# A change to a kernel

A Trainium2 kernel in Tile. Each change is traced through the code before it is run; then its result is given, and at the end why.

## The inputs

From the reference program:

~~~python
D_MODEL = 1024
BATCH = 1
SEQ = 512
DEPTH = 2
DEC_BATCH = 8
DEC_SEQ = 8
PAST_LEN = 4096
PAGE_SIZE = 128
N_MIXERS = 2
N_HGRN = (DEPTH + 1) // 2
N_S5 = DEPTH // 2
HG_HEAD_DIM = 128
HG_HEADS = D_MODEL // HG_HEAD_DIM
HG_QK_SCALE = HG_HEAD_DIM ** -0.5
CHUNK = 16
S5_GROUP = 16
S5_GROUPS = D_MODEL // S5_GROUP
S5_STATE = 64
D_FF = -(-8 * D_MODEL // (3 * 256)) * 256
PLE_DIM = 256
ALPHA = (2 * DEPTH) ** 0.25
BETA = (8 * DEPTH) ** -0.25
LN_EPS = 1e-5
RMS_EPS = 1e-6
kernel_name = 'hgrn2_s5_hybrid_decoder_step'
~~~

The reference program's inputs, by name, type and shape:

~~~text
x_prompt: float32 [1, 512, 1024]
x_sample: float32 [8, 8, 1024]
state_hgrn: float32 [1, 8, 8, 128, 128]
state_s5_re: float32 [1, 8, 64, 64]
state_s5_im: float32 [1, 8, 64, 64]
p_prompt: float32 [2, 1, 512, 256]
p_sample: float32 [2, 8, 8, 256]
hg_w_in: float32 [1, 1024, 4096]
hg_lower_bounds: float32 [1, 1024]
hg_gnorm_w: float32 [1, 128]
hg_w_out: float32 [1, 1024, 1024]
s5_a_re: float32 [1, 64, 64]
s5_a_im: float32 [1, 64, 64]
s5_b_re: float32 [1, 64, 64, 16]
s5_b_im: float32 [1, 64, 64, 16]
s5_c_re: float32 [1, 64, 16, 64]
s5_c_im: float32 [1, 64, 16, 64]
s5_d: float32 [1, 1024]
s5_log_step: float32 [1, 64]
s5_w_glu: float32 [1, 1024, 2048]
ln_mix_w: float32 [2, 1024]
ln_mix_b: float32 [2, 1024]
ffn_w_gate_up: float32 [2, 1024, 5632]
ffn_w_down: float32 [2, 2816, 1024]
ln_ffn_w: float32 [2, 1024]
ln_ffn_b: float32 [2, 1024]
ple_w_proj: float32 [2, 256, 1024]
ple_w_gate: float32 [2, 1024, 1024]
ple_norm_w: float32 [2, 1024]
~~~

## The kernel

This version passes the check below. Parts that the changes do not touch are left out, as marked.

~~~python
import math
from contextlib import ExitStack, contextmanager
import concourse.bass as bass
import concourse.tile as tile
from concourse import mybir
from concourse._compat import with_exitstack
FP32 = mybir.dt.float32
FP32R = mybir.dt.float32r
BF16 = mybir.dt.bfloat16
U32 = mybir.dt.uint32
ACT = mybir.ActivationFunctionType
OP = mybir.AluOpType
D = 1024
KD = D // 128
T = 576
NB = 288
NP = 512
H = 8
DFF = 2816
NF = DFF // 128
CHUNKS = [list(range(0, 8)), list(range(8, 16)), list(range(16, 22))]
ALPHA = 4.0 ** 0.25
QK = 128 ** -0.5
LN_EPS = 1e-5
RMS_EPS = 1e-6
NG = 64
BLOCKS = [[(0, 224), (512, 576)], [(224, 512)]]
KA = 28
R_W = 5
R_RAW = 2
LOAD_MM = 10
SPLIT_MM = 5
LOAD_S5 = 30
REST_MM = 6
W0 = 2
GW = (3, 10)
SEGS = [(0, 0, 288), (1, 0, 288)]
LAST_AT = [0, 1, 2] + list(range(8, 27))
ZY = (2, 2)
SY = (6, 8)
SPLIT_S5 = 14
SCAN_AT = ([2, 4, 10, 16, 20, 26, 30, 34, 38, 42]+list(range(44,60,2))+[60, 64, 68, 78], [2, 4, 6, 9, 12, 15, 17, 19, 21, 23]+list(range(24,32))+[32, 35, 39, 43])
QWAIT = 5
SIDE = 1
OCT = 7
ZFIRST = 4
LNEXP = "natural_log_exp_and_others"
def weight_order():
    o = []
    for h in range(H):
        if h % 2 == 0:
            for k in range(KD):
                for c in range(2):
                    o.append(("hg_w_in", 0, k, 2 * D + h * 128 + c * 128))
        for part in (1, 0, 3):
            for k in range(KD):
                o.append(("hg_w_in", 0, k, part * D + h * 128))
    for m in range(KD):
        for k in range(KD):
            o.append(("hg_w_out", 0, k, m * 128))
    for i in range(2):
        if i == 1:
            for m in range(KD):
                for part in range(2):
                    for k in range(KD):
                        o.append(("s5_w_glu", 0, k, part * D + m * 128))
        for kind, c, f in ffn_order():
            if kind == "up":
                for part in range(2):
                    for k in range(KD):
                        o.append(("ffn_w_gate_up", i, k, part * DFF + f * 128))
            else:
                for m in range(KD):
                    for k in CHUNKS[c]:
                        o.append(("ffn_w_down", i, k, m * 128))
        if i == 0:
            o += ple_proj_order(0)
        for m in range(KD):
            for k in range(KD):
                o.append(("ple_w_gate", i, k, m * 128))
        if i == 0:
            o += ple_proj_order(1)
    return o
def ple_proj_order(i):
    return [("ple_w_proj", i, k, m * 128) for m in range(KD) for k in range(2)]
def ffn_order():
    out = []
    for c, fs in enumerate(CHUNKS):
        for j, f in enumerate(fs):
            out.append(("up", c, f))
            if j == 0 and c:
                out.append(("down", c - 1, None))
    out.append(("down", len(CHUNKS) - 1, None))
    return out
N_SLOTS = len(weight_order()) // 8
@with_exitstack
def hybrid_decoder_kernel(ctx: ExitStack, tc: tile.TileContext, a: dict):
    nc = tc.nc
    ctx.enter_context(tc.manual_schedule())
    const = ctx.enter_context(tc.tile_pool(name="const", bufs=1))
    xp = ctx.enter_context(tc.tile_pool(name="xp", bufs=1))
    wp = ctx.enter_context(tc.tile_pool(name="wp", bufs=1))
    psum = ctx.enter_context(tc.tile_pool(name="psum", bufs=1, space=bass.MemoryType.PSUM))
    def bank(tag, bufs):
        return psum.tile([128, 512], FP32, tag=tag, name=tag, bufs=bufs)
    def mm_bank():
        return bank("mm", 4)
    def tr_bank():
        return bank("tr", 2)
    cst = const.tile([128, 352], FP32, name="cst")
# ... lines 111 to 114 left out
    vec = const.tile([128, 11, KD], FP32, name="vec")
    eps = const.tile([128, 4], FP32, name="eps")
# ... lines 117 to 120 left out
    EPS_LN, EPS_RMS, ONE, ZERO = (eps[:, i:i + 1] for i in range(4))
    ones = {}
    for n in (128, 512, 1024):
        ones[n] = const.tile([128, 128], FP32, name=f"ones{n}")
        nc.vector.memset(ones[n], 1.0 / n)
    sgn = const.tile([128, 2], FP32, name="sgn")
# ... lines 127 to 130 left out
    SGN, NSG = sgn[:, 0:1], sgn[:, 1:2]
    xf_t = xp.tile([128, KD * T], FP32, name="xf")
    xf = xf_t.rearrange("p (b k c) -> p b k c", b=2, k=KD)
    xfh = xf_t.rearrange("p (k c) -> p k c", k=KD)
    XH, XL = {}, {}
    def block_tiles(kind, dtype, tiles, blk):
        tiles[blk] = XS[0].tile([128, KD, NB], dtype, tag=f"{kind}{blk}", name=f"{kind}{blk}")
        return tiles[blk]
    XS = []
    def act(out, in_, func, bias=None, scale=1.0):
        nc.scalar.activation(out, in_, func, bias=ZERO if bias is None else bias, scale=scale)
    def copy(out, in_):
        nc.scalar.activation(out, in_, ACT.Copy)
    def tt(out, x, y, op, eng=None):
        (eng or nc.vector).tensor_tensor(out, x, y, op=op)
    def stt(out, x, s, y, op0, op1):
        nc.vector.scalar_tensor_tensor(out, x, s, y, op0=op0, op1=op1)
    def f32(ap):
        return ap.bitcast(FP32)
# ... lines 150 to 154 left out
    def w_dma():
        i = st["dma"]
        if i >= N_SLOTS:
            return
        st["dma"] += 1
        raw_t[i] = wp.tile([128, 1024], FP32, tag="wraw", name="wraw", bufs=R_RAW)
        st["queue"].dma_start(raw_t[i], a["w"][i])
        loaded[i] = st["t"]
    def w_conv(force=False):
# ... lines 164 to 174 left out
        pool, _, bufs, _ = rings[n]
# ... lines 176 to 179 left out
        hi_t[i] = pool.tile([128, 1024], FP32R, tag="whi" + n, name="whi", bufs=bufs)
        lo_t[i] = pool.tile([128, 1024], FP32R, tag="wlo" + n, name="wlo", bufs=bufs)
# ... lines 182 to 184 left out
    def w_rest():
        i = rests.pop(0)[1]
        tt(lo_t[i], raw_t.pop(i), f32(hi_t[i]), OP.subtract, st["lo"])
        w_dma()
    def passed(n):
        st["t"] += n
        if rests and rests[0][0] <= st["t"]:
            w_rest()
        w_conv()
    @contextmanager
    def more_weights(bufs, limit):
        with tc.tile_pool(name="wx", bufs=bufs) as pool:
            rings["ext"] = [pool, bufs, bufs, limit]
            yield
            assert pos["freed"] >= limit
            del rings["ext"]
    pos = {"i": 0, "freed": 0}
    def take(n):
        p = pos["i"]
        pos["i"] += n
        return p
    def w_ap(p, width=128):
        s, o = divmod(p, 8)
        while s not in hi_t:
            if st["conv"] not in raw_t:
                w_rest()
            w_conv(True)
        while rests and rests[0][1] <= s:
            w_rest()
        return hi_t[s][:, o * 128:o * 128 + width], lo_t[s][:, o * 128:o * 128 + width]
    def free_to(p):
        while (pos["freed"] + 1) * 8 <= p:
            n = owner.pop(pos["freed"])
            pos["freed"] += 1
            rings[n][1] += 1
    def mm3(out, whi, wlo, rhi, rlo, start, stop):
        nc.tensor.matmul(out, whi, rhi, start=start, stop=False)
        nc.tensor.matmul(out, whi, rlo, start=False, stop=False)
        nc.tensor.matmul(out, wlo, rhi, start=False, stop=stop)
        passed(1)
    def unit(out, p, ks, rh, rl, blk, first=True, last=True):
        n = len(ks)
        for j, k in enumerate(ks):
            hi, lo = w_ap(p + j)
            mm3(out, hi, lo, rh(k, blk), rl(k, blk), first and j == 0, last and j == n - 1)
            yield
    later, tails, slow = [], {}, []
    def after(n, blk, fn):
        later.append([n, blk, fn])
    def tick():
        for it in list(later):
            it[0] -= 1
            if it[0] <= 0:
                later.remove(it)
                it[2]()
        for b in list(tails):
            step(tails[b])
    def settle(blk):
        for it in list(later):
            if it[1] == blk:
                later.remove(it)
                it[2]()
        if blk in tails:
            run(tails.pop(blk))
    def go(g):
        for n, _ in enumerate(g):
            if n % 2:
                tick()
    def run(g):
        for _ in g:
            pass
    def step(g, n=1):
        for _ in range(n):
            if next(g, StopIteration) is StopIteration:
                return False
        return True
    def cols(blk):
        return slice(blk * NB, blk * NB + NB)
    def x_hi(k, blk):
        return XH[blk][:, k, :]
    def x_lo(k, blk):
        return XL[blk][:, k, :]
    class LayerNorm:
        def __init__(self, pool, blk, w, b, permute):
            self.pool, self.blk, self.w, self.b, self.permute = pool, blk, w, b, permute
            self.cs = None
        def t(self, tag, bufs=2):
            return self.pool.tile([128, NB], FP32, tag=tag, name=tag, bufs=bufs)
        def y(self, m):
            return xf[:, self.blk, m, :]
        def added(self, m):
            if m == 1:
                self.s4 = self.t("ln_s4")
                tt(self.s4, self.y(0), self.y(1), OP.add)
            elif 1 < m < 4:
                tt(self.s4, self.s4, self.y(m), OP.add)
            elif m == 4:
                self.s = self.t("ln_s")
                tt(self.s, self.s4, self.y(m), OP.add, nc.gpsimd)
            elif m > 4:
                tt(self.s, self.s, self.y(m), OP.add, nc.gpsimd)
            self.n = m + 1
            if m == 3:
                after(SY[self.blk], self.blk, self.start)
        def start(self):
            tails[self.blk] = self.tail()
            step(tails[self.blk])
        def tail(self):
            ps = bank("o", 1)
            nc.tensor.matmul(ps[:, :NB], ones[512], self.s4, start=True, stop=True)
            cs = self.t("ln_c")
            copy(cs, ps[:, :NB])
            yield
            q = self.t("ln_q")
            sq = None
            for m in range(KD):
                while self.n <= m:
                    yield
                tt(self.y(m), self.y(m), cs, OP.subtract)
                if sq is not None:
                    tt(q, q, sq, OP.add)
                sq = self.t("ln_sq") if m else None
                act(sq if m else q, self.y(m), ACT.Square)
                yield
            tt(q, q, sq, OP.add)
            yield
            yield
            ps = tr_bank()
            nc.tensor.matmul(ps[:, :NB], ones[1024], self.s, start=True, stop=True)
            ps2 = tr_bank()
            nc.tensor.matmul(ps2[:, :NB], ones[1024], q, start=True, stop=True)
            nc.scalar.preload_act_table_set(LNEXP)
            yield
            md, u = cs, q
            tt(md, ps[:, :NB], cs, OP.subtract)
            act(u, md, ACT.Square)
            tt(u, ps2[:, :NB], u, OP.subtract)
            act(u, u, ACT.Ln, bias=EPS_LN)
            act(u, u, ACT.Exp, scale=-0.5)
            yield
            yield
            tt(md, md, u, OP.mult)
            z = {}
            for m in range(KD + 1):
                if m < KD:
                    z[m] = self.t("ln_z")
                    tt(z[m], self.y(m), u, OP.mult)
                    tt(z[m], z[m], md, OP.subtract)
                if m:
                    self.rest(m - 1)
                if m < KD:
                    zi, yo = z.pop(m), self.y(m)
                    if self.permute:
                        zi = zi.rearrange("p (k s) -> p s k", s=8)
                        yo = yo.rearrange("p (s k) -> p s k", s=8)
                    act(yo, zi, ACT.Identity, bias=vec[:, self.b, m:m + 1], scale=vec[:, self.w, m:m + 1])
                    copy(XH[self.blk][:, m, :], self.y(m))
                for _ in range(ZY[self.blk]):
                    yield
        def rest(self, m):
            hi = XH[self.blk][:, m, :]
            tt(XL[self.blk][:, m, :], self.y(m), f32(hi), OP.subtract, nc.gpsimd if m % 2 else None)
    def hgrn():
        es = ExitStack()
        hp = es.enter_context(tc.tile_pool(name="hp", bufs=1))
# ... lines 350 to 352 left out
        for l in (16, 32, 64, 128):
            segm[l] = hp.tile([128, T], BF16, name=f"seg{l}")
            nc.gpsimd.memset(segm[l], 1.0)
            nc.gpsimd.memset(segm[l][:, 0:NP:l], 0.0)
            nc.gpsimd.memset(segm[l][:, NP:T:8], 0.0)
        att_sb, ats_sb = [], []
        for i in range(2):
            t1 = hp.tile([128, 4, 128], FP32, name=f"att{i}")
            nc.gpsimd.memset(t1, 0.0)
            att_sb.append(t1)
            t2 = hp.tile([128, 64], FP32, name=f"ats{i}")
            nc.gpsimd.memset(t2, 0.0)
            ats_sb.append(t2)
        lbt = hp.tile([128, 5, KD], FP32, name="lbt")
        tt(lbt[:, 0], vec[:, 0], vec[:, 0], OP.max)
        tt(lbt[:, 0], vec[:, 0], lbt[:, 0], OP.subtract)
        act(lbt[:, 0], lbt[:, 0], ACT.Exp)
        nc.vector.reciprocal(lbt[:, 1], lbt[:, 0])
        tt(lbt[:, 2], lbt[:, 0], lbt[:, 1], OP.mult)
        tt(lbt[:, 3], lbt[:, 2], lbt[:, 2], OP.subtract)
        lb = lbt[:, 3]
        def t576(tag, bufs=1):
            return hp.tile([128, T], FP32, tag=tag, name=tag, bufs=bufs)
        V = {}
        hd = {}
        sides = []
        def two_units(p, ks=range(KD)):
            pss = []
            for blk in range(2):
                ps = mm_bank()
                pss.append(ps)
                yield from unit(ps[:, :NB], p, list(ks), lambda k, b: xhih[:, k, cols(b)],
                                lambda k, b: xloh[:, k, cols(b)], blk)
            free_to(p + 8)
            hd["ps"] = pss
        def proj(h):
            if h % 2 == 0:
                p = take(16)
                V[h // 2] = hp.tile([128, 5, 256], FP32, tag="V", name="V", bufs=2)
# ... lines 392 to 407 left out
        def eight(x):
            return x.rearrange("p (n l) -> p n l", l=8)
        def pairs(x, l):
            v = x[:, :NP].rearrange("p (n two l) -> p n two l", two=2, l=l)
            return v[:, :, 0, :], v[:, :, 1, :]
        def level(x, i, l):
            return x[:, i * 256:i * 256 + 256].rearrange("p (n l) -> p n l", l=l)
        LEVELS = list(enumerate((16, 32, 64)))
        def decay(h, d, ps):
# ... lines 417 to 421 left out
            L = t576("L")
# ... lines 423 to 435 left out
        def factors(d, ps):
            b, k = d["b"], d["k"]
            qg = d["qg"] = hp.tile([128, 2, T], FP32, tag="qg", name="qg", bufs=2)
# ... lines 439 to 442 left out
            KH, QH = d["KH"], d["QH"] = t576("KH"), t576("QH")
            KL = d["KL"] = hp.tile([128, 768], FP32, tag="KL", name="KL")
            QL = d["QL"] = hp.tile([128, 768], FP32, tag="QL", name="QL")
            K2 = d["K2"] = t576("K2")
            E2 = d["E2"] = t576("E2", 2)
            S0 = d["S0"] = hp.tile([128, 8, 128], FP32, tag="S0", name="S0", bufs=2)
# ... lines 449 to 497 left out
        def scan(h):
# ... lines 499 to 501 left out
            kT = hp.tile([128, 5, 128], FP32, tag="kT", name="kT")
# ... lines 503 to 506 left out
            vm = hp.tile([128, 8, 128], FP32, tag="vm", name="vm")
# ... lines 508 to 517 left out
            S = hp.tile([128, 4, 128], FP32, tag="S", name="S")
# ... lines 519 to 524 left out
            So = hp.tile([128, 8, 128], FP32, tag="So", name="So")
# ... lines 526 to 599 left out
        XS.append(ctx.enter_context(tc.tile_pool(name="xs", bufs=1, side="right")))
# ... lines 601 to 607 left out
    def split_head(m, b):
        n = 0
        for t0, t1 in BLOCKS[b]:
            o, c = xfh[:, m, t0:t1], slice(n, n + t1 - t0)
            n += t1 - t0
            copy(XH[b][:, m, c], o)
            tt(XL[b][:, m, c], o, f32(XH[b][:, m, c]), OP.subtract)
    def residual(m, blk, ps):
        y = xf[:, blk, m, :]
        stt(y, y, ALPHA, ps, OP.mult, OP.add)
    norm_pool = []
    def open_norm(w, b, permute):
        cm = tc.tile_pool(name="lnp", bufs=2, side="right")
        norm_pool.append(cm)
        pool = cm.__enter__()
        return [LayerNorm(pool, blk, w, b, permute) for blk in range(2)]
    def close_norm():
        norm_pool.pop().__exit__(None, None, None)
    def mix_out():
# ... lines 627 to 630 left out
        for m in range(4):
            ps = mm_bank()
            held.append(ps)
            for _ in unit(ps[:, :NB], p0 + m * 8, list(range(7)), x_hi, x_lo, 0, last=False):
# ... lines 635 to 638 left out
                n += 1
        run(g)
        es.close()
        ln = open_norm(1, 2, False)
        for b in range(2):
            split_head(7, b)
        for blk in range(2):
# ... lines 646 to 650 left out
        with more_weights(4, (p0 + 64) // 8):
            for blk in range(2):
                for m in range(KD):
                    if blk == 0 and m < 4:
                        ps = held[m]
                        run(unit(ps[:, :NB], p0 + m * 8 + 7, [7], x_hi, x_lo, 0, first=False))
                    else:
                        ps = mm_bank()
                        go(unit(ps[:, :NB], p0 + m * 8, list(range(KD)), x_hi, x_lo, blk))
                    residual(m, blk, ps[:, :NB])
                    ln[blk].added(m)
                    if blk == 1:
                        free_to(p0 + m * 8 + 8)
    def ffn(i, first, background=None, before_norm=None):
        es = ExitStack()
        fp = es.enter_context(tc.tile_pool(name="fp", bufs=2))
        es2 = ExitStack()
        bg = iter(())
        hhi, hlo = {}, {}
        def h_hi(f, blk):
            return hhi[f][:, cols(blk)]
        def h_lo(f, blk):
            return hlo[f][:, cols(blk)]
        def act_units(f, blk, psg, psu):
            c = cols(blk)
            if blk == 0:
                hhi[f] = fp.tile([128, T], FP32R, tag="hhi", name="hhi", bufs=10)
                hlo[f] = fp.tile([128, T], FP32R, tag="hlo", name="hlo", bufs=10)
            s = fp.tile([128, NB], FP32, tag="fs", name="fs", bufs=2)
            act(s, psg[:, :NB], ACT.Silu)
            tt(s, s, psu[:, :NB], OP.mult)
            copy(hhi[f][:, c], s)
            tt(hlo[f][:, c], s, f32(hhi[f][:, c]), OP.subtract)
        order = ffn_order()
        n = 0
        while n < len(order):
            kind, c, f = order[n]
            if kind == "up":
                fs = [f]
                p = pos["i"]
                if n == 0:
                    fs = CHUNKS[0][:first]
                    n += first - 1
                    es2.enter_context(more_weights(2 * first - R_W, p // 8 + 2 * first))
                take(16 * len(fs))
                for blk in range(2):
                    if len(fs) > 1:
                        settle(blk)
                        if blk:
                            close_norm()
                    for j, ff in enumerate(fs):
                        psg = mm_bank()
                        go(unit(psg[:, :NB], p + 16 * j, list(range(KD)), x_hi, x_lo, blk))
                        psu = mm_bank()
                        go(unit(psu[:, :NB], p + 16 * j + 8, list(range(KD)), x_hi, x_lo, blk))
                        act_units(ff, blk, psg, psu)
                        if blk == 1:
                            free_to(p + 16 * j + 16)
                        step(bg, 2)
                if len(fs) > 1:
                    es2.close()
                    if background:
                        bg = background(es2)
            else:
                ks = CHUNKS[c]
                nk = len(ks)
                p = take(nk * KD)
                if c < len(CHUNKS) - 1:
                    for m in range(KD):
                        for blk in range(2):
                            ps = mm_bank()
                            go(unit(ps[:, :NB], p + m * nk, ks, h_hi, h_lo, blk))
                            y = xf[:, blk, m, :]
                            if c == 0:
                                residual(m, blk, ps[:, :NB])
                            else:
                                tt(y, y, ps[:, :NB], OP.add)
                            step(bg, 2)
# ... lines 729 to 744 left out
            if n == len(order) - 3:
                run(bg)
                es2.close()
                es2.enter_context(more_weights(2, (pos["i"] + 16 * 2 + len(CHUNKS[-1]) * KD) // 8))
        es2.close()
        es.close()
    def embeddings(i, pool):
        raw, hi, lo = (pool.tile([128, 2, T], d, tag=n, name=n)
                       for n, d in (("praw", FP32), ("phi", FP32R), ("plo", FP32R)))
        nc.gpsimd.dma_start(raw, a["p"][i])
        def split():
            for k in range(2):
                copy(hi[:, k], raw[:, k])
                tt(lo[:, k], raw[:, k], f32(hi[:, k]), OP.subtract)
        return (hi, lo), split
    def ple_proj(pj, pin):
        hi, lo = pin
        p = take(16)
        for m in range(KD):
            for blk in range(2):
                ps = mm_bank()
                run(unit(ps[:, :NB], p + 2 * m, [0, 1], lambda k, b: hi[:, k, cols(b)],
                         lambda k, b: lo[:, k, cols(b)], blk))
                copy(pj[:, m, cols(blk)], ps[:, :NB])
                yield
            free_to(p + 2 * m + 2)
    def ple_gate(i, pj, pp, segs, emit, wait, second=None):
        p = take(64)
        qs = {}
        def gated(m, seg, ps):
            blk, c0, c1 = seg
            n = c1 - c0
            s = pp.tile([128, NB], FP32, tag="ps", name="ps", bufs=2)
            act(s[:, :n], ps, ACT.Sigmoid)
            e = pj[:, m, blk * NB + c0:blk * NB + c1]
            tt(e, e, s[:, :n], OP.mult)
            if m == 0:
                qs[seg] = pp.tile([128, NB], FP32, tag="pq", name="pq", bufs=2)[:, :n]
                act(qs[seg], e, ACT.Square)
            else:
                sq = pp.tile([128, NB], FP32, tag="psq", name="psq", bufs=1)[:, :n]
                act(sq, e, ACT.Square)
                tt(qs[seg], qs[seg], sq, OP.add)
        def finish(seg, light=False):
            blk, c0, c1 = seg
            n = c1 - c0
            ps = tr_bank()
            nc.tensor.matmul(ps[:, :n], ones[1024], qs[seg], start=True, stop=True)
            r = pp.tile([128, NB], FP32, tag="pr", name="pr", bufs=1)[:, :n]
            nc.scalar.preload_act_table_set(LNEXP)
            yield
            act(r, ps[:, :n], ACT.Ln, bias=EPS_RMS)
            act(r, r, ACT.Exp, scale=-0.5)
            yield
            for m in range(KD):
                e = pj[:, m, blk * NB + c0:blk * NB + c1]
                if light:
                    act(e, e, ACT.Identity, scale=vec[:, 9 + i, m:m + 1])
                    tt(e, e, r, OP.mult, nc.gpsimd)
                else:
                    stt(e, e, vec[:, 9 + i, m:m + 1], r, OP.mult, OP.mult)
                x = xf[:, blk, m, c0:c1]
                tt(x, x, e, OP.add, nc.gpsimd if light or m % 2 else None)
                emit(m, seg)
                if light or m % 4 == 3:
                    yield
        def start(n, light=False):
            tails[n] = finish(segs[n], light)
            step(tails[n])
        for n, seg in enumerate(segs):
            blk, c0, c1 = seg
            if c0 == 0:
                settle(blk)
                if blk:
                    close_norm()
                    if second:
                        second()
            for m in range(KD):
                ps = mm_bank()[:, :c1 - c0]
                go(unit(ps, p + 8 * m, list(range(KD)), lambda k, b: x_hi(k, b)[:, c0:c1],
                        lambda k, b: x_lo(k, b)[:, c0:c1], blk))
                if n == len(segs) - 1:
                    free_to(p + 8 * m + 8)
                gated(m, seg, ps)
            if n < len(segs) - 1:
                after(wait, 2, lambda n=n: start(n))
        return start
    zw_d = nc.dram_tensor("zw_scratch", (128, NG, 128), FP32).ap()
    mg_d = nc.dram_tensor("mg_scratch", (128, NG, 128), FP32).ap()
    cl_d = nc.dram_tensor("cl_scratch", (128, NG, 128), FP32).ap()
    wt_d = nc.dram_tensor("wt_scratch", (8 * NG, 128), FP32).ap()
    u_d = nc.dram_tensor("u_scratch", (2, KD, 8, 16, 8, 36), FP32).ap()
    y_d = nc.dram_tensor("y_scratch", (2, KD, 8, 16, 8, 36), FP32).ap()
    lam8 = const.tile([128, 2, NG], FP32, name="lam8")
    ZL = const.tile([128, NG, 10], FP32, name="zl")
    def s5_prep(es):
        sp = es.enter_context(tc.tile_pool(name="sp", bufs=1))
        return s5_prep_steps(sp)
    def s5_prep_steps(sp):
        def s64(name):
            return sp.tile([128, NG], FP32, name=name)
        par = sp.tile([128, 3, NG], FP32, name="par")
        nc.gpsimd.dma_start(par, a["s5p"])
        are, aim = par[:, 0], par[:, 1]
        V = nc.vector
# ... lines 850 to 856 left out
        MAGIC = 12582912.0
# ... lines 858 to 871 left out
        lr = sp.tile([128, 9, NG], FP32, name="lr")
        li = sp.tile([128, 9, NG], FP32, name="li")
# ... lines 874 to 912 left out
        V.tensor_scalar(c1, cr, NSG, None, op0=OP.mult)
        V.tensor_scalar(c2, ci, -1.0, None, op0=OP.mult)
        yield
        wri = sp.tile([128, 8, NG], FP32, tag="big", name="wri", bufs=2)
# ... lines 917 to 925 left out
        wts = sp.tile([128, 4, 128], FP32, tag="big", name="wts", bufs=2)
# ... lines 927 to 929 left out
        zt = sp.tile([16, 112], FP32, name="zt")
# ... lines 931 to 935 left out
        sd = sp.tile([128, 16], FP32, name="sd")
        nc.gpsimd.dma_start(sd, a["s5d"])
        bst = []
        for j in range(3):
            t = sp.tile([128, 5, 16], FP32, name=f"bst{j}")
# ... lines 941 to 944 left out
        def load(b):
            bc = sp.tile([128, 4, 4, 16], FP32, tag="bc", name="bc", bufs=2)
            nc.sync.dma_start(bc, a["s5bc"][:, b])
            wr = sp.tile([128, 4, 2, 64], FP32, tag="wr", name="wr", bufs=2)
            nc.sync.dma_start(wr, bass.AP(tensor=wt_d.tensor, offset=wt_d.offset + 4 * b * 128,
                                          ap=[[NG * 128, 8], [0, 16], [1, 512]]))
            bt = sp.tile([128, 4, 2, 64], FP32, tag="bT", name="bT", bufs=2)
            sbt = a["s5bt"]
            nc.sync.dma_start(bt, bass.AP(tensor=sbt.tensor, offset=sbt.offset + b * 512,
                                          ap=[[0, 8], [NG * 128, 16], [1, 512]]))
            ld[b] = bc, wr, bt
        def coeffs(b):
            bc, wr, bt = ld[b]
            g = slice(4 * b, 4 * b + 4)
            t = sp.tile([128, 4, 16], FP32, tag="bt", name="bt")
# ... lines 960 to 963 left out
            cl = sp.tile([128, 4, 9, 16], FP32, tag="cl", name="cl", bufs=3)
            ct = sp.tile([128, 4, 9, 16], FP32, tag="big", name="ct", bufs=2)
# ... lines 966 to 972 left out
        def inputs(b):
            bc, wr, bt = ld.pop(b)
            g = slice(4 * b, 4 * b + 4)
            zw = sp.tile([128, 4, 2, 64], FP32, tag="zw", name="zw", bufs=1)
            z2 = sp.tile([128, 4, 2, 64], FP32, tag="big", name="z2", bufs=2)
            tt(zw, wr[:, :, 0:1, :].to_broadcast([128, 4, 2, 64]), bt, OP.mult)
            tt(z2[:, :, 0], wr[:, :, 1], bt[:, :, 1], OP.mult)
            tt(z2[:, :, 1], wr[:, :, 1], bt[:, :, 0], OP.mult)
            tt(zw[:, :, 0], zw[:, :, 0], z2[:, :, 0], OP.subtract)
            stt(zw[:, :, 1], zw[:, :, 1], -1.0, z2[:, :, 1], OP.mult, OP.subtract)
            nc.gpsimd.dma_start(zw_d[:, g, :], zw.rearrange("p g r k -> p g (r k)"))
        def lag_kernels(b):
            cl = cls.pop(b)
            half, bb = divmod(b, 8)
            if bb == 0:
                kt[half] = sp.tile([128, 8, 128], FP32, name="kt", tag="kt", bufs=2)
            ps = tr_bank()
            bf = bst[b % 3].rearrange("p g c -> p (g c)")
            for j in range(4):
                nc.tensor.matmul(ps[32 * j:32 * j + 32, 0:128], bf[:, 16 * j:16 * j + 32],
                                 cl[:, j, 0:8, :].rearrange("p t c -> p (t c)"), start=True, stop=True)
            copy(kt[half][:, bb, :], ps[:, 0:128])
            stt(kt[half][:, bb, 0:16], idpat, sd[:, b:b + 1], kt[half][:, bb, 0:16], OP.mult, OP.add)
        def toeplitz(half, s, j):
            dst = mg_d[16 * s:16 * s + 16].rearrange("c (b j) k -> c b j k", j=4)
            nc.gpsimd.dma_start(dst[:, half * 8:half * 8 + 8, j, 16 * s:128],
                                kt[half][32 * j:32 * j + 16, :, 0:128 - 16 * s])
# ... lines 1000 to 1017 left out
        while todo:
            toeplitz(*todo.pop(0))
            if len(todo) % 4 == 0:
                yield
    U, HS = {}, {}
    def chunk_tiles(kind, tiles, blk):
        t = block_tiles(kind, FP32, {}, blk)
        tiles[blk] = t.rearrange("p k c -> p (k c)").rearrange("p (g k) -> p g k", k=36)
    def feature_rows(scratch):
        return scratch.rearrange("s c g k -> (c g) s k")
    def step_rows(scratch):
        return scratch.rearrange("s c g k -> (s c) (g k)")
    def s5_emit(m, seg):
        blk = seg[0]
        nc.sync.dma_start(feature_rows(u_d[blk, m]), xf[:, blk, m, :].rearrange("p (s k) -> p s k", k=36))
        if m == 2:
            chunk_tiles("xh", U, blk)
        for n in range(KD) if m == KD - 1 else ():
            u_load(n, blk)
    def u_load(m, blk):
        nc.sync.dma_start(U[blk][:, 8 * m:8 * m + 8, :].rearrange("p g k -> p (g k)"), step_rows(u_d[blk, m]))
    def products(w, o, x):
        ps = mm_bank()
        xo = x[:, 8 * o:8 * o + 8, :].rearrange("p g k -> p (g k)")
        for j in range(8):
            c = slice(36 * j, min(36 * j + 64, NB))
            for r in (0, 64):
                nc.tensor.matmul(ps[r:r + 64, c], w[:, j, r:r + 64], xo[:, c], start=True, stop=True)
                passed(0.2)
        return ps[:, :NB].rearrange("p (g k) -> p g k", k=36)
    def octet(pool, src, o, tag, bufs, eng=None):
        t = pool.tile([128, 8, 128], FP32, tag=tag, name=tag, bufs=bufs)
        (eng or nc.sync).dma_start(t, src[:, 8 * o:8 * o + 8, :])
        return t
    def z_part(blk, o, zw):
        v = products(zw, o, U[blk])
        g = slice(8 * o, 8 * o + 8)
        if blk == 0:
            copy(HS[0][:, g, 1:KA], v[:, :, 0:KA - 1])
            copy(ZL[:, g, 0:9], v[:, :, KA - 1:36])
        else:
            copy(HS[1][:, g, 1:36], v[:, :, 0:35])
            copy(ZL[:, g, 9:10], v[:, :, 35:36])
    def lag_part(blk, o, mg):
        v = products(mg, o, U[blk])
        copy(U[blk][:, 8 * o:8 * o + 8, :], v)
    def out_part(blk, o, cl, pool):
        v = products(cl, o, HS[blk])
        y = U[blk][:, 8 * o:8 * o + 8, :]
        tt(y, y, v, OP.add)
        t = pool.tile([128, 8, 36], FP32, tag="yo", name="yo", bufs=3)
        act(t, y, ACT.Gelu_apprx_tanh)
        nc.sync.dma_start(step_rows(y_d[blk, o]), t.rearrange("p g k -> p (g k)"))
    def y_load(blk, m, yt):
        nc.sync.dma_start(yt.rearrange("p (s k) -> p s k", k=36), feature_rows(y_d[blk, m]))
        yield
        if m == 0:
            block_tiles("xh", FP32R, XH, blk)
            block_tiles("xl", FP32R, XL, blk)
        copy(XH[blk][:, m, :], yt)
        tt(XL[blk][:, m, :], yt, f32(XH[blk][:, m, :]), OP.subtract, nc.gpsimd if m % 2 else None)
        yield
    def chunk_state(j):
        return HS[0][:, :, j] if j < KA else HS[1][:, :, j - KA]
    def advance(out, hj, z, n=None, work=None):
        def b(t):
            return t if n is None else t[:, :, None].to_broadcast([128, NG, n])
        sh = [128, NG] if n is None else [128, NG, n]
        m, c = work or [const.tile(sh, FP32, tag=t, name=t, bufs=2) for t in ("am", "ac")]
        lrb, lib = b(lam8[:, 0]), b(lam8[:, 1])
        tt(m, hj, lrb, OP.mult)
        tt(c[0:64], hj[64:128], lib[64:128], OP.mult)
        tt(c[64:128], hj[0:64], lib[0:64], OP.mult)
        tt(m, m, z, OP.add)
        tt(out, m, c, OP.add)
    def chunk_scan(j0, j1):
        for j in range(j0, j1):
            advance(chunk_state(j + 1), chunk_state(j), ZL[:, :, 0] if j + 1 == KA else chunk_state(j + 1))
            yield
    def layer0_to_1():
        right = ExitStack()
        pins = []
        def before_norm():
            pool = right.enter_context(tc.tile_pool(name="p0", bufs=1, side="right"))
            pin, split = embeddings(0, pool)
            pins.append(pin)
            return split
        ffn(0, 4, s5_prep, before_norm)
        left = ExitStack()
        pp = left.enter_context(tc.tile_pool(name="pp0", bufs=1))
        pj = pp.tile([128, KD, T], FP32, name="pj")
        for _ in ple_proj(pj, pins[0]):
            tick()
        s5 = {}
        def second():
            right.close()
            st.update(queue=nc.gpsimd, load=LOAD_S5, limit=(pos["i"] + 16) // 8)
            zp = right.enter_context(tc.tile_pool(name="zp", bufs=1, side="right"))
            s5["zw"] = [octet(zp, zw_d, o, "zw", 8, nc.gpsimd) for o in range(8)]
            s5["zp"] = zp
            s5["pin"], split = embeddings(1, zp)
            after(24, 1, split)
        with more_weights(3, (pos["i"] + 64) // 8):
            start = ple_gate(0, pj, pp, [(b, 0, NB) for b in range(2)], s5_emit, GW[0], second)
        st.update(lo=nc.gpsimd, split=SPLIT_S5)
        def octets(pool, bufs, uses, aside=()):
            ring = []
            def load():
                n = len(ring)
                if n < len(uses):
                    src, o = uses[n]
                    ring.append(octet(pool, src, o, "oct", bufs, nc.gpsimd if n in aside else None))
            for _ in range(bufs):
                load()
            for n, (_, o) in enumerate(uses):
                yield o, ring[n]
                load()
        def eights(src):
            return [(src, o) for o in range(8)]
        op_pool = ExitStack()
        op = op_pool.enter_context(tc.tile_pool(name="op", bufs=1, side="right"))
        ring = octets(op, OCT, eights(mg_d) + eights(cl_d), [OCT])
        first = next(ring)
        settle(0)
        for b in range(2):
            chunk_tiles("xl", HS, b)
        nc.vector.memset(HS[0][:, :, 0:1], 0.0)
        for o in range(8):
            z_part(0, o, s5["zw"][o])
            if o == 1:
                start(1, True)
            elif o > 1:
                step(tails[1], 2)
        settle(1)
        run(chunk_scan(1, KA))
        lag_part(0, *first)
        for _ in range(OCT - 1):
            lag_part(0, *next(ring))
        st.update(limit=N_SLOTS)
        left.close()
        pj1 = left.enter_context(tc.tile_pool(name="pp1", bufs=1)).tile([128, KD, T], FP32, name="pj1")
        work = ExitStack()
        wk = work.enter_context(tc.tile_pool(name="wk", bufs=1))
        def samples(tag, n=1):
            t = s5["zp"].tile([128, n, NG, 8], FP32, tag=tag, name="sm")
            return [t[:, i] for i in range(n)]
        h0, = samples("praw")
        nc.gpsimd.dma_start(h0, a["h0"])
        nc.vector.tensor_scalar(HS[0][:, :, KA:36], h0, NSG, None, op0=OP.mult)
        proj = ple_proj(pj1, s5["pin"])
        step(proj, 10)
        for _ in range(8 - OCT):
            lag_part(0, *next(ring))
        run(proj)
        for o in range(ZFIRST):
            z_part(1, o, s5["zw"][o])
        y_loads = {}
        def y_start(b, o):
            if o > 1:
                if (o - 2) % 4 == 0:
                    yts.append(y_pool.tile([128, 4, NB], FP32, tag=y_tags[(o - 2) // 4], name="yt"))
                y_loads[b, o - 2] = y_load(b, o - 2, yts[-1][:, (o - 2) % 4, :])
                step(y_loads[b, o - 2])
        yts, y_pool, y_tags = [], s5["zp"], ("phi", "praw")
        for o in range(8):
            out_part(0, *next(ring), wk)
            y_start(0, o)
        run(ring)
        so, tmp = samples("plo", 2)
        advance(so, HS[0][:, :, KA:36], ZL[:, :, 1:9], 8, (so, tmp))
        nc.vector.tensor_scalar(so, so, NSG, None, op0=OP.mult)
        nc.gpsimd.dma_start(a["s5s"], so)
        scan = chunk_scan(KA, 63)
        for o in range(ZFIRST, 8):
            z_part(1, o, s5["zw"][o])
            if o - ZFIRST < 2:
                y_start(0, 8 + o - ZFIRST)
            step(y_loads[0, o - ZFIRST])
        op_pool.close()
        late = work.enter_context(tc.tile_pool(name="late", bufs=1))
        ring = octets(late, 4, eights(mg_d) + eights(cl_d))
        first = next(ring)
        for m in range(8 - ZFIRST, KD):
            step(y_loads[0, m])
            step(scan)
        right.close()
        y_pool, y_tags = late, ("yt0", "yt1")
        po = wk.tile([128, NG], FP32, name="po")
        def last_states():
            yield from scan
            advance(po, chunk_state(63), ZL[:, :, 9])
            nc.vector.tensor_scalar(po, po, NSG, None, op0=OP.mult)
            nc.gpsimd.dma_start(a["s5o"], po)
            yield
        tails["scan"] = last_states()
        ln = open_norm(3, 4, False)
        gp = work.enter_context(tc.tile_pool(name="gp", bufs=1))
        p0 = take(128)
        with more_weights(3, (p0 + 128) // 8):
            for blk, m in [(b, m) for h in (0, 4) for b in range(2) for m in range(h, h + 4)]:
                p = p0 + 16 * m
                if (blk, m) == (0, 3):
                    settle("scan")
                    st.update(queue=nc.sync, lo=nc.vector, load=LOAD_MM, split=SPLIT_MM)
                    for n in range(8):
                        out_part(1, *next(ring), wk)
                        y_start(1, n)
                    run(ring)
                    y_start(1, 8)
                    y_start(1, 9)
                pss = []
                for n in range(2):
                    pss.append(mm_bank())
                    g = unit(pss[n][:, :NB], p + 8 * n, list(range(KD)), x_hi, x_lo, blk)
                    if blk == 0 and m < 2:
                        for k, _ in enumerate(g):
                            if k % 2:
                                if m:
                                    lag_part(1, *(first or next(ring)))
                                    first = None
                                tick()
                                tick()
                    else:
                        go(g)
                psv, psg = pss
                if blk == 1:
                    free_to(p + 16)
                if (blk, m) == (0, 3):
                    for n in range(KD):
                        step(y_loads[1, n])
                s = gp.tile([128, NB], FP32, tag="gs", name="gs", bufs=3)
                act(s, psg[:, :NB], ACT.Sigmoid)
# ... lines 1250 to 1253 left out
        return left, pj1
    def y_emit(m, seg):
        blk, c0, c1 = seg
        if m % 2:
            nc.sync.dma_start(a["y"][:, m - 1:m + 1, blk * NB + c0:blk * NB + c1], xf[:, blk, m - 1:m + 1, c0:c1])
    xq = ExitStack()
    xqp = xq.enter_context(tc.tile_pool(name="xq", bufs=1, side="right"))
    xhih = xqp.tile([128, KD, T], FP32R, name="xhi")
    xloh = xqp.tile([128, KD, T], FP32R, name="xlo")
    pieces = [(slice(k, k + 4), slice(t0, t1)) for t0, t1 in ((0, 256), (256, T)) for k in (0, 4)]
    w_dma()
    for n, (k, c) in enumerate(pieces):
        nc.sync.dma_start(xfh[:, k, c], a["xt"][:, k, c])
        if n == 0:
            w_dma()
    nc.sync.dma_start(cst, a["cst"])
    nc.sync.dma_start(vec, a["vec"])
    for n, (k, c) in enumerate(pieces):
        if n < 2:
            w_conv(True)
            w_rest()
        copy(xhih[:, k, c], xfh[:, k, c])
        tt(xloh[:, k, c], xfh[:, k, c], f32(xhih[:, k, c]), OP.subtract)
    while st["conv"] < W0:
        w_conv(True)
        w_rest()
    mix_out()
    left, pj = layer0_to_1()
    ffn(1, 3)
    pp = left.enter_context(tc.tile_pool(name="pp2", bufs=1))
# ... lines 1284 to 1290 left out
_OUTS = [
# ... lines 1292 to 1297 left out
def _order():
    return [t for b in BLOCKS for t0, t1 in b for t in range(t0, t1)]
def _features():
    return [128 * m + 16 * g + c for m in range(KD) for c in range(16) for g in range(8)]
def _layout(i):
    import numpy as np
    def arr(n):
        return np.asarray(i[n])
# ... lines 1306 to 1320 left out
    def tokens(p, s):
        return np.concatenate([p.reshape(NP, -1), s.reshape(64, -1)], 0)
    def feat(x):
        return x.T.reshape(-1, 128, T).transpose(1, 0, 2)
    def perm(x):
        sh = x.shape[:-1]
        return x[..., _order()].reshape(*sh, 2, 36, 8).swapaxes(-1, -2).reshape(*sh, T)
    z["xt"] = c(feat(tokens(arr("x_prompt"), arr("x_sample"))[:, ft]))
    pp, ps = arr("p_prompt"), arr("p_sample")
    z["p"] = c(np.stack([perm(feat(tokens(pp[l], ps[l]))) for l in range(2)]))
    def cols(v):
        return v.reshape(KD, 128).T
# ... lines 1333 to 1352 left out
    def rip(re, im):
        return np.concatenate([re, im], 0)
# ... lines 1355 to 1368 left out
def _unlayout(r):
    import numpy as np
    y = np.empty((T, D), np.float32)
    rows = np.asarray(r["y"]).reshape(128, KD, 2, 8, 36).transpose(2, 4, 3, 1, 0).reshape(T, D)
    y[np.ix_(_order(), _features())] = rows
    c = np.ascontiguousarray
    hgs = np.asarray(r["hgs"]).transpose(2, 0, 1, 3)
    o, s = np.asarray(r["s5o"]), np.asarray(r["s5s"])
    return (c(y[:NP])[None], c(y[NP:]).reshape(8, 8, D), c(r["hgp"])[None, None],
            c(o[:64].T)[None, None], c(o[64:].T)[None, None],
            c(hgs)[None], c(s[:64].transpose(2, 1, 0))[None], c(s[64:].transpose(2, 1, 0))[None])
def kernel(**inputs):
# ... lines 1381 to 1386 left out
    for n, v in ins.items():
        aps[n] = nc.dram_tensor(f"in_{n}_dram", v.shape, mybir.dt.from_np(v.dtype), kind="ExternalInput").ap()
        arrays[f"in_{n}_dram"] = v
    for n, shape in _OUTS:
        aps[n] = nc.dram_tensor(f"out_{n}_dram", shape, FP32, kind="ExternalOutput").ap()
# ... lines 1392 to 1396 left out
~~~

## The check

Each version is built for the chip and then run in the instruction-level simulator with its race detector on. The run must end, and the outputs must be finite and agree with the reference within bounds. A version can fail by a data race, a semaphore race, a deadlock, NaN or inf, wrong values, a read of memory that it has not written, or a refusal by the build. The simulator fills memory that was never written with NaN and refuses most reads of bytes that still belong to an earlier tile. Tile gives a tile its slot at its first write; tiles of one tag take their slots in the order in which the code first writes them, while other ready work may be reordered; a deadlock over slots is found when the kernel is built. The race detector takes semaphore waits and drains, with what follows from them, as order. Queue order serves between TensorE's matmuls and transposes, except in the row-tile case below; on another engine it does not order a compute instruction's write after an earlier compute instruction's read, whatever the distance. It also counts as data races, when nothing orders them, two engines on one PSUM bank and 32-partition quadrant, reads included; two matmuls from different row tiles of one tiling mode into one bank and quadrant; and two Pool instructions in which different Q7 cores both read or both write the same 16 partitions, the cores being counted from each operand's start partition. A wait on an engine's compute instruction covers its earlier compute instructions. Most reads of SBUF or PSUM bytes last written under another tensor's name are refused, padding included.

## Change 1, to the kernel above

~~~diff
--- before.py
+++ after.py
@@ -32,18 +32,22 @@
 SPLIT_MM = 5
 LOAD_S5 = 30
 REST_MM = 6
+GA = 2
+FA = 1
 W0 = 2
 GW = (3, 10)
 SEGS = [(0, 0, 288), (1, 0, 288)]
 LAST_AT = [0, 1, 2] + list(range(8, 27))
-ZY = (2, 2)
-SY = (6, 8)
+ZY = ((2, 2), (2, 2), (2, 2), (2, 2))
+SY = ((6, 8), (6, 8), (6, 8), (6, 8))
+QY = ((2, 2), (2, 2), (2, 2), (2, 2))
 SPLIT_S5 = 14
 SCAN_AT = ([2, 4, 10, 16, 20, 26, 30, 34, 38, 42]+list(range(44,60,2))+[60, 64, 68, 78], [2, 4, 6, 9, 12, 15, 17, 19, 21, 23]+list(range(24,32))+[32, 35, 39, 43])
 QWAIT = 5
 SIDE = 1
 OCT = 7
-ZFIRST = 4
+SA = (1, 1)
+LATE = 6
 LNEXP = "natural_log_exp_and_others"
 def weight_order():
     o = []
@@ -234,7 +238,7 @@
     def tick():
         for it in list(later):
             it[0] -= 1
-            if it[0] <= 0:
+            if it[0] <= 0 and it in later:
                 later.remove(it)
                 it[2]()
         for b in list(tails):
@@ -267,6 +271,7 @@
     class LayerNorm:
         def __init__(self, pool, blk, w, b, permute):
             self.pool, self.blk, self.w, self.b, self.permute = pool, blk, w, b, permute
+            self.site = w // 2
             self.cs = None
         def t(self, tag, bufs=2):
             return self.pool.tile([128, NB], FP32, tag=tag, name=tag, bufs=bufs)
@@ -285,7 +290,7 @@
                 tt(self.s, self.s, self.y(m), OP.add, nc.gpsimd)
             self.n = m + 1
             if m == 3:
-                after(SY[self.blk], self.blk, self.start)
+                after(SY[self.site][self.blk], self.blk, self.start)
         def start(self):
             tails[self.blk] = self.tail()
             step(tails[self.blk])
@@ -307,8 +312,8 @@
                 act(sq if m else q, self.y(m), ACT.Square)
                 yield
             tt(q, q, sq, OP.add)
-            yield
-            yield
+            for _ in range(QY[self.site][self.blk]):
+                yield
             ps = tr_bank()
             nc.tensor.matmul(ps[:, :NB], ones[1024], self.s, start=True, stop=True)
             ps2 = tr_bank()
@@ -325,21 +330,22 @@
             yield
             tt(md, md, u, OP.mult)
             z = {}
-            for m in range(KD + 1):
+            for m in range(KD + 2):
                 if m < KD:
-                    z[m] = self.t("ln_z")
+                    z[m] = self.t("ln_z", 2)
                     tt(z[m], self.y(m), u, OP.mult)
-                    tt(z[m], z[m], md, OP.subtract)
-                if m:
-                    self.rest(m - 1)
-                if m < KD:
-                    zi, yo = z.pop(m), self.y(m)
+                if 0 < m <= KD:
+                    n = m - 1
+                    zi, yo = z.pop(n), self.y(n)
+                    tt(zi, zi, md, OP.subtract)
                     if self.permute:
                         zi = zi.rearrange("p (k s) -> p s k", s=8)
                         yo = yo.rearrange("p (s k) -> p s k", s=8)
-                    act(yo, zi, ACT.Identity, bias=vec[:, self.b, m:m + 1], scale=vec[:, self.w, m:m + 1])
-                    copy(XH[self.blk][:, m, :], self.y(m))
-                for _ in range(ZY[self.blk]):
+                    act(yo, zi, ACT.Identity, bias=vec[:, self.b, n:n + 1], scale=vec[:, self.w, n:n + 1])
+                    copy(XH[self.blk][:, n, :], self.y(n))
+                if m > 1:
+                    self.rest(m - 2)
+                for _ in range(ZY[self.site][self.blk]):
                     yield
         def rest(self, m):
             hi = XH[self.blk][:, m, :]
@@ -680,7 +686,7 @@
             act(s, psg[:, :NB], ACT.Silu)
             tt(s, s, psu[:, :NB], OP.mult)
             copy(hhi[f][:, c], s)
-            tt(hlo[f][:, c], s, f32(hhi[f][:, c]), OP.subtract)
+            after(FA, 3, lambda: tt(hlo[f][:, c], s, f32(hhi[f][:, c]), OP.subtract))
         order = ffn_order()
         n = 0
         while n < len(order):
@@ -782,12 +788,12 @@
                 qs[seg] = pp.tile([128, NB], FP32, tag="pq", name="pq", bufs=2)[:, :n]
                 act(qs[seg], e, ACT.Square)
             else:
-                sq = pp.tile([128, NB], FP32, tag="psq", name="psq", bufs=1)[:, :n]
-                act(sq, e, ACT.Square)
-                tt(qs[seg], qs[seg], sq, OP.add)
+                act(s[:, :n], e, ACT.Square)
+                after(GA, 3, lambda: tt(qs[seg], qs[seg], s[:, :n], OP.add))
         def finish(seg, light=False):
             blk, c0, c1 = seg
             n = c1 - c0
+            settle(3)
             ps = tr_bank()
             nc.tensor.matmul(ps[:, :n], ones[1024], qs[seg], start=True, stop=True)
             r = pp.tile([128, NB], FP32, tag="pr", name="pr", bufs=1)[:, :n]
@@ -1058,11 +1064,13 @@
         else:
             copy(HS[1][:, g, 1:36], v[:, :, 0:35])
             copy(ZL[:, g, 9:10], v[:, :, 35:36])
-    def lag_part(blk, o, mg):
+    def lag_part(blk, o, mg, refill):
         v = products(mg, o, U[blk])
+        refill()
         copy(U[blk][:, 8 * o:8 * o + 8, :], v)
-    def out_part(blk, o, cl, pool):
+    def out_part(blk, o, cl, refill, pool):
         v = products(cl, o, HS[blk])
+        refill()
         y = U[blk][:, 8 * o:8 * o + 8, :]
         tt(y, y, v, OP.add)
         t = pool.tile([128, 8, 36], FP32, tag="yo", name="yo", bufs=3)
@@ -1130,13 +1138,12 @@
             for _ in range(bufs):
                 load()
             for n, (_, o) in enumerate(uses):
-                yield o, ring[n]
-                load()
+                yield o, ring[n], load
         def eights(src):
             return [(src, o) for o in range(8)]
         op_pool = ExitStack()
         op = op_pool.enter_context(tc.tile_pool(name="op", bufs=1, side="right"))
-        ring = octets(op, OCT, eights(mg_d) + eights(cl_d), [OCT])
+        ring = octets(op, OCT, eights(mg_d) + eights(cl_d) + eights(mg_d), [OCT])
         first = next(ring)
         settle(0)
         for b in range(2):
@@ -1169,8 +1176,20 @@
         for _ in range(8 - OCT):
             lag_part(0, *next(ring))
         run(proj)
-        for o in range(ZFIRST):
+        for o in range(8):
             z_part(1, o, s5["zw"][o])
+        so, tmp = samples("plo", 2)
+        advance(so, HS[0][:, :, KA:36], ZL[:, :, 1:9], 8, (so, tmp))
+        nc.vector.tensor_scalar(so, so, NSG, None, op0=OP.mult)
+        nc.gpsimd.dma_start(a["s5s"], so)
+        po = wk.tile([128, NG], FP32, name="po")
+        def last_states():
+            yield from chunk_scan(KA, 63)
+            advance(po, chunk_state(63), ZL[:, :, 9])
+            nc.vector.tensor_scalar(po, po, NSG, None, op0=OP.mult)
+            nc.gpsimd.dma_start(a["s5o"], po)
+            yield
+        scan = last_states()
         y_loads = {}
         def y_start(b, o):
             if o > 1:
@@ -1182,34 +1201,19 @@
         for o in range(8):
             out_part(0, *next(ring), wk)
             y_start(0, o)
-        run(ring)
-        so, tmp = samples("plo", 2)
-        advance(so, HS[0][:, :, KA:36], ZL[:, :, 1:9], 8, (so, tmp))
-        nc.vector.tensor_scalar(so, so, NSG, None, op0=OP.mult)
-        nc.gpsimd.dma_start(a["s5s"], so)
-        scan = chunk_scan(KA, 63)
-        for o in range(ZFIRST, 8):
-            z_part(1, o, s5["zw"][o])
-            if o - ZFIRST < 2:
-                y_start(0, 8 + o - ZFIRST)
-            step(y_loads[0, o - ZFIRST])
+            step(scan, SA[0])
+        for o in range(8):
+            lag_part(1, *next(ring))
+            if o < 2:
+                y_start(0, 8 + o)
+            step(y_loads[0, o])
+            step(scan, SA[1])
         op_pool.close()
         late = work.enter_context(tc.tile_pool(name="late", bufs=1))
-        ring = octets(late, 4, eights(mg_d) + eights(cl_d))
-        first = next(ring)
-        for m in range(8 - ZFIRST, KD):
-            step(y_loads[0, m])
-            step(scan)
+        ring = octets(late, LATE, eights(cl_d))
         right.close()
         y_pool, y_tags = late, ("yt0", "yt1")
-        po = wk.tile([128, NG], FP32, name="po")
-        def last_states():
-            yield from scan
-            advance(po, chunk_state(63), ZL[:, :, 9])
-            nc.vector.tensor_scalar(po, po, NSG, None, op0=OP.mult)
-            nc.gpsimd.dma_start(a["s5o"], po)
-            yield
-        tails["scan"] = last_states()
+        tails["scan"] = scan
         ln = open_norm(3, 4, False)
         gp = work.enter_context(tc.tile_pool(name="gp", bufs=1))
         p0 = take(128)
@@ -1222,23 +1226,13 @@
                     for n in range(8):
                         out_part(1, *next(ring), wk)
                         y_start(1, n)
-                    run(ring)
                     y_start(1, 8)
                     y_start(1, 9)
                 pss = []
                 for n in range(2):
                     pss.append(mm_bank())
                     g = unit(pss[n][:, :NB], p + 8 * n, list(range(KD)), x_hi, x_lo, blk)
-                    if blk == 0 and m < 2:
-                        for k, _ in enumerate(g):
-                            if k % 2:
-                                if m:
-                                    lag_part(1, *(first or next(ring)))
-                                    first = None
-                                tick()
-                                tick()
-                    else:
-                        go(g)
+                    go(g)
                 psv, psg = pss
                 if blk == 1:
                     free_to(p + 16)
~~~

### Trace

1. Hunks in order.
   - Constants: GA, FA, SA, LATE and QY are new; ZY and SY become four rows; ZFIRST goes.
   - `tick`: adds the test `it in later`.
   - LayerNorm: `site = w // 2`, QY yields, a three-stage z loop (tag `ln_z`, XH, XL).
   - `act_units`: the hlo subtract is deferred under key 3 (tags `fs`, `hlo`).
   - `gated`: the square goes into `s` (tag `ps`), `psq` is gone, the add into `qs` is deferred; `finish` calls `settle(3)`.
   - `lag_part` and `out_part` take `refill`; `octets` yields `load`.
   - `layer0_to_1`: ring uses mg, cl, mg (24); z_part(1) for all octets first; samples, `po` and `last_states` earlier; lag_part(1) moves into its own loop; the `late` ring has 6 buffers and cl only.

2. Do the indices stay in range? The printed norms use w = 1 and w = 3, so sites 0 and 1. `vec` has 11 columns and `9 + i` belongs to the RMS weights, so norm weights lie in 1..8 and w//2 is at most 3 for an odd w of 7. The ffn's `open_norm` is left out. Four rows suffice.

3. z loop by hand.
   - m=0: z[0] = y(0)*u; nothing else.
   - m=1: z[1] is written, then z[0] -= md, act writes y(0), XH 0 is copied.
   - m=2: z[2] takes z[0]'s slot (`bufs` 2); z[0]'s last reader, the Identity act, was issued at m=1. Then n=1, and rest(0).
   - m=8: n=7, rest(6). m=9: rest(7) only; the first two ifs are false.

   Every XH[m] precedes its XL[m], and y(n) is overwritten only after z[n] took its product. The loop has two more yields, but the printed consumers call `settle(blk)`, which runs the generator out. No slot cycle arises, as z[m-2] is finished one trip before.

4. Does the deferred hlo write come before its reader? The lambda holds f, c and s as locals of one `act_units` call, so nothing is rebound. FA=1, so the first tick fires it. `go` ticks at n = 1, 3, 5, 7.
   - f=0, blk 0: the next unit's second k fires it, long before `fs` comes round to that slot (two act_units later, with 8 ticks between each).
   - Chunk 0: f=7, blk 1 fires during up 8; down 0 follows that.
   - Chunk 2: f=21 is directly followed by the last down. Blk 0's half fires during blk 1's up unit. Blk 1's half waits for the first tick in the down; with `go` that comes after k index 1, while f=21 is index 5 of 16..21.

   The last down's own lines are left out; the printed downs use `go`. On the printed pattern the write precedes the read. The fp pool closes after these ticks.

5. Tag `hlo` has 10 buffers. The deferred first writes stay in f order. At f=9 ten tiles exist and down 0 is already issued; f=10 takes f=0's slot, whose readers were down 0. No cycle.

6. Gated add: the act Square overwrites `s` after `tt(e, e, s)` has read it, an ACT write after a DVE read that Tile's tracking makes a wait. The add reads `s` two ticks later; the next `gated` is four ticks off, and `ps` has two slots. For m=7 of segment 0 the add has count 2 and the start has 3, and `settle(3)` at the head of `finish` flushes anyway. For segment 1, `start(1, True)` comes with no ticks between; `settle(3)` runs the m=7 add before the matmul reads `qs`. The complete sum is therefore read.

7. Can `settle(3)` inside a tick fire something twice? `tick` walks a copy; an entry removed by the nested settle fails `it in later`. The lists compare by their lambdas, which differ, so a different entry is not mistaken for it. The guard closes that.

8. Ring counts. Seven loads 0..6 at first `next`. Use n calls `load` after its products, so index n+7 takes slot n after its matmuls are issued. lag_part(0): uses 0..6 and then 7; index 7 goes by the gpsimd queue as before. out_part(0): uses 8..15 = cl 0..7. lag_part(1): uses 16..23 = mg 0..7. The last load, 23, is made at use 16. Tuple widths: `lag_part(blk, o, mg, refill)` and `out_part(blk, o, cl, refill, pool)` match three yielded items. All 24 are consumed before `op_pool.close()`.

9. Moved reads and writes in the S5 part.
   - z_part(1, o) reads U[1], whose loads were issued by `s5_emit` before `settle(1)` returned; lag_part(1, o) overwrites U[1] only afterwards.
   - `samples("plo", 2)` needs 4096 bytes in a 4608-byte tag; `plo`'s earlier reader is ple_proj, ended by `run(proj)`.
   - The samples advance reads HS[0][KA:36], written from h0 before, and ZL 1:9, written by z_part(0).
   - Scan from KA: j=28 reads HS[1][0], written by `chunk_scan(1, KA)` at j=27, and HS[1][1], written by z_part(1) for all 64 groups beforehand. The last j=62 writes HS[1][35]; then ZL 9 is read, also written by z_part(1).

   Each read has an earlier writer under the same name.

10. XH[0] takes tag `xh0` from U[0], and XL[0] takes `xl0` from HS[0], at `step(y_loads[0, 0])`. Are U[0] and HS[0] finished? out_part(0) has run for all octets, the samples advance was moved ahead of it, and the interleaved scan touches only HS[1]. So the release does not depend on later code. y_start(0, 8) and (0, 9) come at o=0 and o=1; y_loads 6 and 7 exist before steps o=6 and o=7. All eight are finished before `right.close()`, which frees `phi` and `praw`.

11. Scan and block 1: 16 steps are taken in the two loops, the rest by ticks, and `settle("scan")` precedes out_part(1), so HS[1] is complete. `xh1` and `xl1` are retaken only at `step(y_loads[1, n])`, after out_part(1).

12. The `late` ring now starts only at the first `next(ring)`, at (0, 3), after `gp` is open. Late allocation in an older pool already occurs: yt0 and yt1 are first used there too. Six loads, then indices 6 and 7 after uses 0 and 1; no use waits on a later load. U[1]'s lag values were written in the earlier loop, before the `tt(y, y, v)`.

13. Space with six buffers (bytes per partition): const about 7456; xf 18432; wp 2*4096 + 5*8192 = 49152; xs 4*9216 = 36864; pj1 18432; wk 256 + 3456 = 3712; late 6*4096 + 2*4608 = 33792; lnp 6 tags*2*1152 = 13824; gp 3456; wx 3*8192 = 24576. Sum 209696. The Trainium skill's SBUF page gives about 208 KiB usable, 212992; about 3 KiB remain. The earlier phase with zp 46592 and op 28672 in place of late, lnp, gp and wx sums to 209312. Hidden const tiles could eat the margin, but the named ones cover the visible uses.

14. PSUM: no tag changes. In the GLU units the interleaved lag products are gone, so fewer `mm` banks are taken between `pss` writes. Added ACT, DVE and DMA operands are all SBUF or already legal PSUM reads; the refill DMA touches SBUF and DRAM only.

15. Weighing: no fault was found. The riskiest new access is the deferred blk 1 hlo of f=21, closed by the first `go` tick coming ahead of index 5; next is the margin of about 3 KiB. The forecast is that the version passes.

Verdict before the run: it passes the check (chance of passing: 80 in 100).

### Result

The version was refused by the build.

~~~text
ValueError: Not enough space for pool "late" with 33 kb per partition, max_allocated=0 in MemoryType.SB. There was 31.4375 kb per partition left
  Pool allocated at kernel.py:1212
  line 1387, in kernel: hybrid_decoder_kernel(tc, aps)
~~~

## Trying a fix

The message refuses pool "late": it asks for 33 kb (6*4096 + 2*4608 = 33792 bytes) and finds 31.4375 kb (32192). `late` is opened after `op_pool.close()` but before `right.close()`, so `zp` is still allocated. Live then are const 7456, xf 18432, wp 49152, xs 36864, pj1 18432, wk 3712 and zp 46592, together 180640. From about 208 KiB that leaves about 32,200, which agrees with the message's 32192. `LATE = 6` set the fault off: four buffers took 25600. Step 13 counted `zp` in place of `late`, never both. A repair must find 1600 bytes at that point. All eight y_loads have finished, so `zp` has no user left. Closing it first keeps six buffers, which a smaller `LATE` would not.

~~~diff
--- before.py
+++ after.py
@@ -1210,7 +1210,7 @@
             step(scan, SA[1])
         op_pool.close()
+        right.close()
         late = work.enter_context(tc.tile_pool(name="late", bufs=1))
         ring = octets(late, LATE, eights(cl_d))
-        right.close()
         y_pool, y_tags = late, ("yt0", "yt1")
         tails["scan"] = scan
~~~

With `zp` closed, 78784 bytes are free when `late` asks for 33792. The later peak with lnp, gp and wx is 209696, leaving about 3 KiB, unless the left-out GLU lines hold more. `late` now overlaps former `zp` bytes, whose last uses all precede its first writes in program order. The deferred `hlo` subtract against the unprinted last down remains the main risk that this refusal could have hidden. Chance of passing: 80 in 100.

The patched version passed the check.

The run confirms that six buffers fit once `right.close()` stands first, and that no fault lay behind the refusal; it was made in the simulator, not on a chip. It does not confirm the margin of about 3 KiB. The patch cures the fault for the check and keeps the whole change. It gives up the separate bytes of `late` and `zp`: first writes in `late` may wait for last uses in `zp`.

## Why change 1 failed

The deciding rule is that a pool's whole size must fit beside every pool still open at the line that opens it, whatever its tiles' first writes come to. The message shows this by naming the line that opens the pool and the space that was left for it; the usable size of about 208 KiB is from the Trainium skill's SBUF page. Before the change the same order was harmless, because `octets(late, 4, ...)` kept the pool small enough to stand beside `zp`.

On a chip. The build refuses this version, so no program exists and nothing reaches a chip.

The trace in hindsight. Step 13 went wrong. Both of its sums are right, but they assume that `zp` goes before `late` comes. The moment that it left out, `zp` together with `late`, is 180640 + 33792 = 214432, which exceeds the step's own limit of 212992 by 1440 before any hidden tile. All of its terms already stood in the step.

Step 12 is true of the first `next(ring)` at `(0, 3)`: that is when the ring's tiles are first written. This governs slots, not the pool's space, which the step leaves out. Step 15 then ranked the margin of about 3 KiB, taken at the wrong moment, only as the second risk.

The trace named no fault, so its forecast of a pass was wrong. The deferred `hlo` write that it feared most did no harm in the patched version's run.

To carry over. When a change makes a pool larger, or moves the line that opens or closes a pool, add up the space at each line that opens a pool, with every pool opened before it and closed only later, as `zp` is here by `right.close()`, and not only at the phase where the buffers are used.
